# A change to a kernel

A Trainium2 kernel in raw Bass. Each change is traced through the code before it is run; then its result is given, and at the end why.

## The inputs

From the reference program:

~~~python
D_MODEL = 1024
BATCH = 1
SEQ = 256
DEPTH = 2
GRID_W = 64
EPS = 1e-6
Q_BLOCK = 128
ROPE_THETA = 10000.0
NEG_INF = -1e30
N_GROUPS = 4
GROUP_WIDTH = D_MODEL // N_GROUPS
MIX_WIDTH = N_GROUPS * GROUP_WIDTH
D_FF = 256 * ((8 * D_MODEL // 3 + 255) // 256)
NA_HEAD_DIM = 64
NA_HEADS = GROUP_WIDTH // NA_HEAD_DIM
NA_KH = 8
NA_KW = 16
MLA_HEADS = 4
MLA_V = GROUP_WIDTH // MLA_HEADS
MLA_NOPE = 64
MLA_ROPE = 32
MLA_Q_RANK = D_MODEL // 4
MLA_KV_RANK = D_MODEL // 8
DIFF_HEADS = 4
DIFF_V = GROUP_WIDTH // DIFF_HEADS
DIFF_QK = DIFF_V // 2
GQA_HEADS = 4
GQA_KV_HEADS = 2
GQA_DIM = GROUP_WIDTH // GQA_HEADS
T5_BUCKETS = 32
T5_MAX_DIST = 128
A_IN = 3 * NA_HEADS * NA_HEAD_DIM
B_IN = MLA_Q_RANK + MLA_KV_RANK + MLA_ROPE
C_IN = 3 * DIFF_HEADS * DIFF_V
D_IN = (GQA_HEADS + 2 * GQA_KV_HEADS) * GQA_DIM
IN_WIDTH = A_IN + B_IN + C_IN + D_IN
IN_SPLITS = [A_IN, A_IN + B_IN, A_IN + B_IN + C_IN]
DEPTH_2 = 1
HEAD_DIM = 64
RMS_EPS = 1e-6
NEG_INF_2 = -1e30
MOBA_TOPK = 3
def setup_inputs(seed=0):
    out = dict(first_inputs(seed))
    for name, value in second_inputs(seed + 1).items():
        if name != "x":
            out[name + "_2"] = value
    return out
def setup_inputs(seed=0):
    import zlib
    import numpy as np
    out = dict(_drawn_inputs(seed))
    spreads = {}
    factors = {'na_q_norm': 3.113,
     'na_k_norm': 3.04,
     'mla_q_lat_norm': 3.051,
     'mla_q_norm': 3.572,
     'mla_k_norm': 2.885,
     'diff_q_norm': 4.296,
     'diff_k_norm': 3.743,
     'gqa_q_norm': 3.563,
     'gqa_k_norm': 2.885,
     'ffn2_norm': 2.677,
     'pool_scale_2': 2.994,
     'sink_logits_2': 27.181}
    for name, (base, spread) in spreads.items():
        noise = np.random.default_rng([zlib.crc32(name.encode()), seed]).standard_normal(out[name].shape)
        drawn = base * np.exp(spread * noise) if base else spread * noise
        out[name] = __import__('jax').numpy.asarray(drawn.astype(out[name].dtype))
    for name, factor in factors.items():
        out[name] = (out[name] * factor).astype(out[name].dtype)
    return out
~~~

## The kernel

This version passes the check below. Parts that the changes do not touch are left out, as marked.

~~~python
from contextlib import ExitStack
import concourse.bass as bass
from concourse import mybir
F32 = mybir.dt.float32
F32R = mybir.dt.float32r
BF16 = mybir.dt.bfloat16
ALU = mybir.AluOpType
ACT = mybir.ActivationFunctionType
AX_X = mybir.AxisListType.X
P = 128
S = 256
T = S // P
D = 1024
DC = D // P
L = 2
# ... lines 16 to 25 left out
PW = W1
RING = 3
SLOT = 2048
SLOTS = 81
FFN1_AT, MIX_AT, FFN2_AT = 1, 34, 49
R_NA, R_MLA, R_DIFF, R_GQA, R_LAM, R_LI, R_1LI, NROW = 0, 128, 320, 384, 512, 640, 641, 642
K_FFN1, K_MIX, K_FFN2, K_BETA, K_QLAT, K_KVLAT, K_A, K_C, K_FINAL, NCOL = 0, 8, 16, 24, 32, 34, 35, 37, 39, 47
I_ID, I_MC, I_MS, I_GC, I_GS, I_NA, I_MB, I_MM, NCONST = 0, 128, 192, 256, 384, 512, 576, 832, 1088
ORDER = [("proj", 0), ("proj", 1), ("norm", "A"), ("proj", 4), ("prep", "A"), ("proj", 3), ("norm", "latent"),
         ("turn", "A"), ("prep", "latent"), ("proj", 5), ("score", 0), ("score", 1), ("latent", 0),
         ("proj", 6), ("norm", "C"), ("soft", 0), ("soft", 1), ("proj", 2), ("probs", 0), ("latent_up", 0),
         ("prep", "C"), ("probs", 1), ("pv", 0), ("norm", "B"), ("turn", "C"), ("pv", 1), ("score", 2),
         ("score", 3), ("soft", 2), ("soft", 3), ("proj", 9), ("prep", "B"), ("proj", 7), ("probs", 2),
         ("norm", "yA"), ("proj", 8), ("probs", 3), ("pv", 2), ("turn", "B"), ("pv", 3), ("norm", "D"),
         ("score", 4), ("score", 5), ("prep", "D"), ("soft", 4), ("probs", 4), ("pv", 4), ("soft", 5),
         ("probs", 5), ("pv", 5), ("score", 6), ("score", 7), ("turn", "D"), ("soft", 6), ("soft", 7),
         ("probs", 6), ("prep", "yA"), ("norm", "yB"), ("probs", 7), ("pv", 6), ("pv", 7), ("norm", "yC"),
         ("yturn", "A"), ("score", 8), ("score", 9), ("soft", 8), ("prep", "yB"), ("prep", "yC"),
         ("soft", 9), ("probs", 8), ("probs", 9), ("pv", 8), ("pv", 9), ("yturn", "B"), ("norm", "yD"),
         ("prep", "yD"), ("yturn", "C"), ("wout", "A"), ("wout", "B"), ("yturn", "D"), ("wout", "C"),
         ("wout", "D")]
UNITS = [("A", 0, 0), ("A", 1, 0), ("C", 0, 0), ("C", 0, 1), ("B", 0, 0), ("B", 1, 0), ("C", 1, 0), ("C", 1, 1),
         ("D", 0, 0), ("D", 1, 0)]
QKT = {"B": 1, "C": 0, "A": 0, "D": 1}
# ... lines 50 to 55 stand in the diff
ORDER2 = [("tproj", 0), ("tproj", 1), ("tproj", 3), ("zproj", 0), ("gate", 0), ("zproj", 4), ("pool", 0),
          ("tproj", 5), ("tproj", 4), ("tproj", 2), ("zproj", 1), ("tproj", 9), ("mixpool", 0), ("zproj", 2),
          ("xturn", 0), ("turn", "b"), ("gate", 1), ("score", 0), ("xturn", 1), ("zproj", 5), ("soft", 0), ("probs", 0), ("tproj", 7),
          ("xturn", 2), ("pv", 0), ("score", 1), ("score", 2), ("tproj", 6), ("xturn", 3), ("soft", 1), ("probs", 1), ("tproj", 8),
          ("tproj", 10), ("soft", 2), ("probs", 2), ("pv", 1), ("turn", "c"), ("pv", 2), ("score", 3),
          ("score", 4), ("split", 0), ("zproj", 3), ("gate", 2), ("soft", 3), ("probs", 3), ("branch", 0),
          ("branch", 1), ("soft", 4), ("probs", 4), ("branch", 2), ("pv", 3), ("pv", 4), ("gate", 3),
          ("score", 5), ("score", 6), ("gate", 4), ("soft", 5), ("yturn", "b"), ("branch", 3), ("split", 1),
          ("gate", 5), ("soft", 6), ("probs", 5), ("branch", 4), ("pv", 5), ("branch", 5), ("probs", 6),
          ("score", 7), ("gate", 6), ("branch", 6), ("soft", 7), ("probs", 7), ("gate", 7), ("pv", 6),
          ("pv", 7), ("branch", 7), ("yturn", "c"), ("split", 2), ("gate", 8), ("branch", 8), ("gate", 9),
          ("gate", 10), ("gate", 11), ("mout", 0), ("branch", 9), ("branch", 10), ("branch", 11),
          ("mout", 1), ("mout", 2), ("mout", 3), ("wout", 0), ("wout", 1), ("wout", 2), ("wout", 3)]
UNITS2 = [("b", 0, 0), ("b", 0, 1), ("b", 1, 0), ("b", 1, 1), ("c", 0, 0), ("c", 0, 1), ("c", 1, 0), ("c", 1, 1)]
TPROJ = [(AX_, PAX), (AX_ + 256, PAX + 256), (BQ, PBQ), (BQ + 256, PBQ + 256), (BK, PBK),
         (CQ, PCQ), (CQ + 256, PCQ + 256), (CK, PCK), (CK + 256, PCK + 256), (CV, PCV), (CV + 256, PCV + 256)]
ZPROJ = [AZ, AZ + 256, BZ, BZ + 256, CZ, CZ + 256]
HEAD = [0, 2, 1, 3]
TURN_FILLS = {"A": 2, "B": 4, "C": 2, "D": 2, "b": 3, "c": 4}
def number(order, pj0, tr0, fills_pj, fills_tr):
    pj, tr = {}, {}
    for step in order:
# ... lines 78 to 81 left out
def pj_fills(step):
    return {"proj": 1, "tproj": 1, "zproj": 1, "latent_up": 4, "gate": 1, "branch": 1}.get(step[0], 0)
# ... lines 84 to 87 left out
        return 1 if step[1] in "ABCD" else 2
    return {"latent": 2, "probs": 2, "pool": 2, "mixpool": 2, "xturn": 1}.get(step[0], 0)
def build(nc, a):
    with ExitStack() as ctx:
        def sb(name, shape, dt=F32):
            return ctx.enter_context(nc.sbuf_tensor(name, shape, dt))
        def sem(name):
            return ctx.enter_context(nc.semaphore(name))
# ... lines 96 to 101 left out
        proj = sb("proj", [P, T, PW])
# ... lines 103 to 123 left out
        raw = [sb(f"raw{i}", [P, SLOT]) for i in range(RING)]
        w_hi = [sb(f"w_hi{i}", [P, SLOT], F32R) for i in range(RING)]
        w_lo = [sb(f"w_lo{i}", [P, SLOT], F32R) for i in range(RING)]
        t5 = qkT[0][0:32, 0:3, :].rearrange("p c s -> p (c s)")
        ident = const[:, I_ID:I_ID + P]
        silu_buf = proj[:, 0, 0:512].rearrange("p (c s) -> p c s", c=2)
# ... lines 130 to 148 left out
        squares2 = proj[:, 1, 0:DC * S]
        acc = ctx.enter_context(nc.psum_tensor("acc", [P, 4, 512], F32))
        pj_all = ctx.enter_context(nc.psum_tensor("pj", [P, 2, 2, 256], F32))
        pj = [pj_all[:, i] for i in range(2)]
        tr = [ctx.enter_context(nc.psum_tensor(f"tr{i}", [P, 4, P], F32)) for i in range(2)]
        def accT(d):
            return acc[:, d // 2, d % 2 * S:d % 2 * S + S]
        def ffn_bank(parity, w):
            if parity == 0:
                return pj[w]
            return tr[w][:].rearrange("p (c a) b -> p c (a b)", c=2)
        def score_ps(u):
            return acc[:, 2 * (u % 2):2 * (u % 2) + 2, :].rearrange("p b (h k) -> p (b h) k", h=2)
        def col(l, at, n=1):
            return cols_buf[:, l, at:at + n]
        def handover_gain(hv, k):
            l, j = divmod(hv, 3)
            if j == 0 and hv:
                return gain2[:, l - 1, k:k + 1]
            return col(l, (K_FFN1, K_MIX, K_FFN2)[j] + k)
        def is_final(hv):
# ... lines 170 to 176 stand in the diff
        first_lo = [sem(f"first_lo{q}") for q in range(3)]
        x_in = [sem(f"x_in{q}") for q in range(4)]
        const_in, t5_in, t5_line, t5_out, t5_skew, out_done = map(
            sem, ("const_in", "t5_in", "t5_line", "t5_out", "t5_skew", "out_done"))
        rpb_skew = [sem(f"rpb_skew{l_}") for l_ in range(L)]
        ones_set, t5_full, out_set = map(sem, ("ones_set", "t5_full", "out_set"))
        x_set = sem("x_set")
        gain2_set = sem("gain2_set")
        hx_set, hl_set = sem("hx_set"), sem("hl_set")
        sqx_set, sqs_set, ss_full, mean_set, xr_set = map(sem, ("sqx_set", "sqs_set", "ss_full", "mean_set", "xr_set"))
        diag_set, rows_full, r_set = map(sem, ("diag_set", "rows_full", "r_set"))
        xn_set = sem("xn_set")
        acc_full = sem("acc_full")
        sumsq, out_ms, out_rstd = map(sem, ("sumsq", "out_ms", "out_rstd"))
        row_in, col_in, final_in = map(sem, ("row_in", "col_in", "final_in"))
        tables_in = sem("tables_in")
        gate_full, up_full, t_set, silu_set, prod_set, scaled_set, ahi_set, act_set = map(
            sem, ("gate_full", "up_full", "t_set", "silu_set", "prod_set", "scaled_set", "ahi_set", "act_set"))
        pj_full, pj_free = [[sem(f"pj_{w}{i}") for i in range(2)] for w in ("full", "free")]
        tr_full, tr_free = [[sem(f"tr_{w}{i}") for i in range(2)] for w in ("full", "free")]
        up_in, nab_in, t5_bias_in = map(sem, ("up_in", "nab_in", "t5_bias_in"))
# ... lines 198 to 221 left out
        for l_ in range(L):
            pj1[l_], tr1[l_], pj_end, tr_end = number(ORDER, pj_end, tr_end, pj_fills, tr_fills)
        pj_stop, tr_stop = [pj_end // L, pj_end], [tr_end // L, tr_end]
        pj2, tr2, _, _ = number(ORDER2, pj_end, tr_end, pj_fills, tr_fills)
        PREP_SET = [s[1] for s in ORDER if s[0] == "prep" and s[1][0] != "y"]
        YNORM_SET = [s[1][1] for s in ORDER if s[0] == "prep" and s[1][0] == "y"]
        U = len(UNITS)
        BH = 6
        def prep_no(l, name):
            return l * len(PREP_SET) + PREP_SET.index(name) + 1
        def ynorm_no(l, name):
            return l * len(YNORM_SET) + YNORM_SET.index(name) + 1
        def root_no(l, name):
            return l * len(ROOTS) + ROOTS.index(name) + 1
        def wait_tr_full(eng, f):
            eng.wait_ge(tr_full[f % 2], f // 2 + 1)
        def wait_tr_done(eng, first, n):
            for f in range(max(first, first + n - 2), first + n):
                eng.wait_ge(tr_free[f % 2], f // 2 + 1)
        def wait_pj_full(eng, f):
            eng.wait_ge(pj_full[f % 2], f // 2 + 1)
        def wait_pj_free(eng, f):
            eng.wait_ge(pj_free[f % 2], f // 2 + 1)
        def slot_width(r):
# ... lines 246 to 251 stand in the diff
        def piece(q):
            return slice(q * (SLOT // 4), (q + 1) * (SLOT // 4))
        TAIL_WIDTH = []
        for step in ORDER2:
            TAIL_WIDTH += {"tproj": [SLOT], "zproj": [SLOT], "gate": [SLOT], "branch": [SLOT // 2],
                           "wout": [SLOT]}.get(step[0], [])
        block = ctx.enter_context(nc.Block())
        @block.sync
        def _(sp):
            def colslot(pos, n=256):
                return raw[pos % RING][:, 0:DC * n].rearrange("p (c n) -> p c n", c=DC)
            def rowslot(pos):
                return raw[pos % RING][:].rearrange("p (c n) -> p c n", c=2)
            first_w = a["ffn1_w_gate"][0, :, 0:256].rearrange("(c p) n -> p c n", p=P)
            for q in range(4):
                two = slice(2 * q, 2 * q + 2)
                sp.dma_start(xT[:, two, :], a["xT"][:, two, :]).then_inc(x_in[q], 16)
# ... lines 269 to 275 stand in the diff
            def rows(w, l, r0):
                return w[bass.ds(l, 1), bass.ds(r0, 256), :].rearrange("o (c p) n -> p (o c) n", p=P)
            def ffn(l, base, wg, wu, wd, late=None):
                if (l, base) != (0, FFN1_AT):
                    load(colslot(base), cols(wg, l, 0), base, l)
                load(colslot(base + 1), cols(wu, l, 0), base + 1, l)
                with sp.Fori(0, FB // 2) as i:
                    for k in range(2):
                        pos = base + 2 + 3 * k
                        load(colslot(pos), cols(wg, l, i * 512 + (k + 1) * 256), pos, l, i)
                        load(colslot(pos + 1), cols(wu, l, i * 512 + (k + 1) * 256), pos + 1, l, i)
                        load(rowslot(pos + 2), rows(wd, l, i * 512 + k * 256), pos + 2, l, i)
                load(rowslot(base + 32), rows(wd, l, (FB - 1) * 256), base + 32, l)
            for l in range(L):
                ffn(l, FFN1_AT, a["ffn1_w_gate"], a["ffn1_w_up"], a["ffn1_w_down"])
                sp.wait_ge(rpb_skew[l], 16 * 8)
                sp.dma_start(bias_buf[:, 1536:3072], a["rpb_skewed"][l]).then_inc(nab_in, 16)
                if l == 0:
                    sp.wait_ge(t5_skew, 16)
                    sp.dma_start(t5_bias, a["t5_skewed"]).then_inc(t5_bias_in, 16)
                for r, (kind, k) in enumerate(MIX_SLOTS, MIX_AT):
                    if kind == "proj":
                        c0, n = IN_BLOCKS[k]
                        load(colslot(r, n), cols(a["w_in"], l, c0, n), r, l)
                    elif kind == "latent_up":
                        load(raw[r % RING][:, 0:slot_width(r)], a["mla_up"][l], r, l)
# ... lines 302 to 311 left out
            for kind, k in ORDER2:
# ... lines 313 to 318 left out
                elif kind == "branch":
                    w = a["w_proj_" + "abc"[k // 4] + "_2"][0]
                    tail_load(raw[r % RING][:, 0:1024].rearrange("p (c n) -> p c n", c=4), col_src(w, 256 * (k % 4)))
                elif kind == "wout":
                    tail_load(rowslot(r), a["w_out_2"][0][k * 256:(k + 1) * 256, :].rearrange("(c p) n -> p c n", p=P))
            for t in range(T):
                sp.wait_ge(out_set, t + 1)
                sp.dma_start(a["out"][0, t * P:(t + 1) * P, :], x_tok[:, t, :]).then_inc(out_done, 16)
            sp.wait_ge(out_done, 16 * T)
        @block.tensor
        def _(pe):
            def begin_tr(f):
                if f // 2:
                    pe.wait_ge(tr_free[f % 2], f // 2)
                return tr[f % 2]
            def begin_pj(f):
                if f // 2:
                    pe.wait_ge(pj_free[f % 2], f // 2)
                return pj[f % 2]
            pe.sem_inc(slot_begun, RING - 1)
            def product(out, lhs, rhs, first, last, begins=False, **kw):
                ins = pe.matmul(out, lhs[0], rhs[0], start=first, stop=False, **kw)
                if begins:
                    ins.then_inc(slot_begun, 1)
# ... lines 343 to 349 stand in the diff
                return lambda k, a0, a1: (views[0][:, k, a0:a1], views[1][:, k, a0:a1])
            def hT(k, a0=0, a1=S):
                return hT_hi[:, k, a0:a1], hT_lo[:, k, a0:a1]
            def sums(hv):
                pe.wait_ge(ones_set, 2)
                pe.wait_ge(sqs_set, hv + 1)
                for w, sq in enumerate((squares, squares2) if is_final(hv) else (squares,)):
                    c0 = 2 * (1 - w) if is_final(hv) else 0
                    for t in range(T):
                        ins = pe.matmul(acc[:, 0, c0 + t:c0 + t + 1], sq[:, t * P:(t + 1) * P], ones[:, 0:1],
                                        start=True, stop=True)
                ins.then_inc(ss_full, 1)
            def root_rows(n, tiles):
                pe.wait_ge(diag_set, n)
                pe.matmul(acc[:, 1, 0:tiles * P], ones[:], diag[:, 0:tiles, :].rearrange("p t q -> p (t q)"),
                          start=True, stop=True).then_inc(rows_full, 1)
            def begin_hi_first(hv, outs, pairs, weights_ready):
                for k in range(DC):
                    weights_ready(k)
                    pe.wait_ge(hx_set, hv * DC + k + 1)
                    for g in range(2):
                        (s0, m0), (s1, m1) = pairs(g, k)[0:2]
                        ins = pe.matmul(outs[g], s0, m0, start=(k + g == 0), stop=False, skip_group_check=True)
                        if k + g == 0:
                            ins.then_inc(slot_begun, 1)
                        pe.matmul(outs[g], s1, m1, start=False, stop=False, skip_group_check=True)
                for k in range(DC):
                    pe.wait_ge(hl_set, hv * DC + k + 1)
                    for g in range(2):
                        s2, m2 = pairs(g, k)[2]
                        ins = pe.matmul(outs[g], s2, m2, start=False, stop=(k == DC - 1), skip_group_check=True)
                return ins
            def gate_first(hv, r, l):
                bank, wv = ffn_bank(0, 0), weights(r, DC, 256)
                def weights_ready(k):
# ... lines 385 to 391 stand in the diff
                begin_hi_first(hv, [bank[:, g, :] for g in range(2)], pairs, weights_ready).then_inc(gate_full, 1)
            def proj_first(hv, f, r, l):
# ... lines 394 to 400 stand in the diff
                begin_hi_first(hv, [bank[:, g, :] for g in range(2)], pairs, weights_ready).then_inc(pj_full[f % 2], 1)
            def ffn_slot(bank, r, l, full, i=None, between=lambda: None):
                wv = slot(r, l, i)
                for c in range(2):
                    for k in range(DC):
                        ins = product(bank[:, c, :], wv(k, c * P, (c + 1) * P), hT(k), k == 0, k == DC - 1,
                                      begins=(c == 0 and k == 0))
                    if c == 0:
                        between()
                ins.then_inc(full, 1)
            def down(r, b, ready, l, i=None, first=False, last=False):
                wv = slot(r, l, i, 2, 1024)
                pe.wait_ge(act_set, ready)
                for d in range(DC):
                    for c in range(2):
                        ins = product(accT(d), wv(c, d * P, (d + 1) * P), [v[:, b % 2, c, :] for v in (act_hi, act_lo)],
                                      first and c == 0 and d % 2 == 0, last and c == 1, begins=(c + d == 0),
                                      skip_group_check=True)
                    if last and d % 2:
                        ins.then_inc(acc_full, 1)
            def row_roots(hv):
                return sum(1 for h in range(hv + 1) if h % 3 != 1)
            def ffn(n, l, base, hv):
# ... lines 424 to 426 left out
                def blocks(pos, b, i, begun=lambda: None, first=False):
                    ffn_slot(ffn_bank(b % 2, 0), pos, l, gate_full, i, begun)
                    ffn_slot(ffn_bank(b % 2, 1), pos + 1, l, up_full, i)
                    down(pos + 2, b - 1, (i * 2 if i is not None else 0) + (g0 + b), l, i, first)
# ... lines 431 to 467 left out
            def turn_probs(u, f0, nh, nk, ready=None):
                for m in range(2):
                    if ready is not None:
# ... lines 471 to 503 left out
            for l in range(L):
                u0, pj_, tr_ = l * U, pj1[l], tr1[l]
                ffn(2 * l, l, FFN1_AT, 3 * l)
                if l == 0:
                    pe.wait_ge(const_in, 16)
                for step in ORDER:
                    kind, k = step
                    if step == ORDER[0]:
                        proj_first(3 * l + 1, pj_[step], SLOT_OF[step], l)
                    elif step == ORDER[1]:
                        token_proj(pj_[step], SLOT_OF[step], l, IN_BLOCKS[k][1], lambda: sums(3 * l + 1))
                    elif kind == "proj":
                        token_proj(pj_[step], SLOT_OF[step], l, IN_BLOCKS[k][1])
                    elif kind == "latent":
                        pe.wait_ge(prep_set, prep_no(l, "latent"))
                        f0 = tr_[step]
                        bank = begin_tr(f0)
                        for j in range(4):
                            ins = pe.transpose(bank[:, j, :], proj[:, j % 2, B0 + j // 2 * P:B0 + (j // 2 + 1) * P], ident)
                        ins.then_inc(tr_full[f0 % 2], 1)
                        bank = begin_tr(f0 + 1)
                        for t in range(T):
                            ins = pe.transpose(bank[:, t, :], proj[:, t, B0 + 256:B0 + 384], ident)
# ... lines 527 to 533 stand in the diff
                            bank = begin_pj(f).rearrange("p a b -> p (a b)")
                            for c in (range(2) if n < 2 else [2]):
                                w0, w1 = (c * 384, (c + 1) * 384) if c < 2 else (768, 1280)
                                ins = product(bank[:, 0:w1 - w0], [v[:, c, t * P:(t + 1) * P] for v in (br_hi, br_lo)],
                                              [v[:, w0:w1] for v in up], c != 1, c != 0, begins=(n + c == 0))
                            ins.then_inc(pj_full[f % 2], 1)
                    elif kind == "turn":
                        pe.wait_ge(prep_set, prep_no(l, k))
                        f0 = tr_[step]
                        if k == "A":
                            turn_blocks(f0, pair_blocks(proj, A0, 4), P)
                        elif k == "B":
                            turn_blocks(f0, [[qk_b[:, t, j * 96:(j + 1) * 96] for t in range(T)] for j in range(8)], 96)
                        elif k == "C":
                            turn_blocks(f0, pair_blocks(proj, C0, 4), P)
                        else:
                            turn_blocks(f0, pair_blocks(proj, D0, 2) + doubled(), P)
                    elif kind == "score":
                        m, t, hf = UNITS[k]
                        if k == 0 or UNITS[k - 1][0] != m:
                            wait_tr_done(pe, tr_[("turn", m)], TURN_FILLS[m])
                        buf = qkT[QKT[m]]
                        tok = slice(t * P, (t + 1) * P)
                        def qk(h):
                            if m == "B":
# ... lines 559 to 566 left out
                    elif kind == "probs":
                        m, t, hf = UNITS[k]
                        if m == "C":
                            pe.wait_ge(prob_set, 4 * l + sum(u[0] == "C" for u in UNITS[:k + 1]))
# ... lines 571 to 573 left out
                    elif kind == "pv":
                        m, t, hf = UNITS[k]
                        f0 = tr_[("probs", k)]
                        if m != "B" and UNITS[k - 1][0] != m:
                            f = pj_[("proj", {"A": 2, "C": 7, "D": 9}[m])]
                            pe.wait_ge(pj_free[f % 2], f // 2 + 1)
                        def v(h, kt):
                            if m == "B":
                                return v_b[:, kt, h * 64:(h + 1) * 64]
                            c0 = {"A": A0 + 512 + HEAD[h] * 64, "C": C0 + 512 + (hf + 2 * h) * 64,
                                  "D": D0 + 384 + HEAD[h] // 2 * 64}[m]
                            return proj[:, kt, c0:c0 + 64]
# ... lines 586 to 590 left out
                    elif kind == "wout":
                        first, last = step == MIX_SLOTS[-4], step == MIX_SLOTS[-1]
                        if first:
                            pe.wait_ge(y_set, u0 + U)
                        r, f = SLOT_OF[step], tr_[("yturn", k)]
# ... lines 596 to 611 left out
            for step in ORDER2:
# ... lines 613 to 635 left out
                elif kind == "pool":
# ... lines 637 to 639 left out
                    for m in range(2):
                        f = tr2[step] + m
                        bank = begin_tr(f)[:].rearrange("p (g a) b -> p g (a b)", g=2)
                        for g in range(2):
                            for kt in range(T):
                                gg = 2 * m + g
                                ins = pe.matmul(bank[:, g, :], proj[:, kt, PAX + gg * P:PAX + (gg + 1) * P],
# ... lines 647 to 657 left out
                elif kind == "turn":
# ... lines 659 to 661 left out
                    if k == "b":
                        pe.wait_ge(k_twice_set, 1)
                        turn_blocks(tr2[step], pair_blocks(proj, PBQ, 4) + doubled(), P)
                    else:
                        turn_blocks(tr2[step], pair_blocks(proj, PCQ, 4) + pair_blocks(proj, PCK, 4), P)
# ... lines 667 to 681 left out
                elif kind == "pv":
# ... lines 683 to 688 left out
                    def v(h, kt):
                        c0 = PBV + hf * 64 if m == "b" else PCV + (4 * hf + HEAD[h]) * 64
                        return proj[:, kt, c0:c0 + 64]
# ... lines 692 to 702 left out
                elif kind == "wout":
# ... lines 704 to 708 left out
        def _(act):
            def look_ahead(r, l, i=None):
                round_slot(r + 2, l, i)
            def round_slot(r, l, i=None, width=None):
                w = width or slot_width(r)
                act.wait_ge(raw_in[r % RING], loads(r, l, i))
                act.wait_ge(slot_begun, number_of(r, l, i))
                act.activation(w_hi[r % RING][:, 0:w], raw[r % RING][:, 0:w], ACT.Copy).then_inc(hi_set, 1)
# ... lines 717 to 732 left out
            def copy_rows(hv):
                n = sum(1 for h in range(hv + 1) if h % 3 != 1)
# ... lines 735 to 741 left out
            def ffn(n, l, base, hv):
# ... lines 743 to 747 left out
                def block_(pos, b, i):
                    look_ahead(pos, l, i)
                    look_ahead(pos + 1, l, i)
                    silu((i * 2 if i is not None else 0) + (g0 + b + 1))
# ... lines 752 to 765 left out
            def copy_fills(f0, n, dst, rows=P, gain=None, l=0):
                for m in range(n):
                    wait_tr_full(act, f0 + m)
                    by = {} if gain is None else {"scale": col(l, gain + m)}
# ... lines 770 to 772 left out
            def squares_of(l, name):
# ... lines 774 to 778 left out
                if name in ("latent", "yA", "yB", "yD"):
                    at = STAT[name][0]
                    if name == "latent":
                        wait_evac([pj_[("proj", 3)], pj_[("proj", 4)]])
                        parts = [(proj[:, t, B0 + c0:B0 + c0 + n], 2 * j + t)
# ... lines 784 to 793 left out
                else:
                    if name == "B":
# ... lines 796 to 801 left out
                    else:
                        blocks, c0, n = {"A": ((0, 1), A0, 512), "C": ((5, 6), C0, 512), "D": ((8, 9), D0, 384)}[name]
                        fills = sorted(pj_[("proj", b)] for b in blocks)
                        wait_evac(fills)
                        src = proj[:, :, c0:c0 + n]
# ... lines 807 to 826 left out
            def evacuate(f, c0, w):
                wait_pj_full(act, f)
                for t in range(T):
                    ins = act.activation(proj[:, t, c0:c0 + w], pj[f % 2][:, t, 0:w], ACT.Copy, scale=xr[:, t:t + 1])
# ... lines 831 to 834 left out
            for q in range(4):
# ... lines 836 to 839 left out
                act.activation(w_hi[1][:, piece(q)], raw[1][:, piece(q)], ACT.Copy).then_inc(
                    first_hi[q] if q < 3 else hi_set, 1)
# ... lines 842 to 844 left out
            for l in range(L):
# ... lines 846 to 857 left out
                for step in ORDER:
                    kind, k = step
                    if kind == "proj":
                        c0, w = IN_BLOCKS[k]
                        look_ahead(SLOT_OF[step], l)
                        if step == ORDER[0]:
# ... lines 864 to 875 left out
                    elif kind == "latent_up":
                        look_ahead(UP_AT, l)
# ... lines 878 to 889 left out
                    elif kind == "turn":
                        copy_fills(tr_[step], TURN_FILLS[k], qkT[QKT[k]], 96 if k == "B" else P,
                                   {"A": K_A, "C": K_C}.get(k), l)
                    elif kind == "norm":
# ... lines 894 to 897 left out
                    elif kind == "wout":
                        if step != ORDER[-1]:
                            look_ahead(SLOT_OF[step], l)
                    elif kind == "score":
                        m = UNITS[k][0]
                        u = u0 + k
                        scale = {"A": None, "B": 96 ** -0.5, "C": None, "D": 0.125}[m]
                        if scale is None:
# ... lines 906 to 924 left out
            for step in ORDER2:
                kind, k = step
                if kind in ("tproj", "zproj", "gate", "branch", "wout"):
# ... lines 928 to 961 left out
                    act.wait_ge(g_set, k + 1)
                    act.activation(gate_buf[k % 3], gate_buf[k % 3], ACT.Sigmoid).then_inc(g_sig, 1)
                elif kind == "mout":
                    act.wait_ge(merged, 9 + k)
                    act.activation(hT_hi[:, 2 * k:2 * k + 2, :], mT[:, 2 * k:2 * k + 2, :], ACT.Copy).then_inc(bh_set, 1)
            for f in (tr2[("yturn", "c")], tr2[("yturn", "c")] + 1):
                wait_tr_full(act, f)
            act.dma_start(final_row, a["final_norm_g_2"].unsqueeze(0).to_broadcast((P, D))).then_inc(final_in, 16)
            for t in range(T):
                act.wait_ge(x_set, 4 * 3 * L + t + 1)
                act.activation(square_out[t][:].rearrange("p a b c -> p (a b c)"), x_tok[:, t, :], ACT.Square,
                               accum_out=stat[:, t:t + 1]).then_inc(sumsq, 1)
        @block.vector
        def _(dve):
            count = {}
            bh = [0]
            def step_(ins, s=vec):
                count[s] = count.get(s, 0) + 1
                ins.then_inc(s, 1)
                dve.wait_ge(s, count[s])
            def mean_root(name, inv, post=None):
# ... lines 983 to 989 stand in the diff
                dve.tensor_tensor(w_lo[r % RING][:, 0:w], raw[r % RING][:, 0:w], w_hi[r % RING][:, 0:w].bitcast(F32),
                                  ALU.subtract).then_inc(lo_set, 1)
            def add_pair(hv, q, scale):
                two = slice(2 * q, 2 * q + 2)
                dve.wait_ge(acc_full, 4 * (hv - 1) + q + 1)
                dve.scalar_tensor_tensor(xT[:, two, :], acc[:, q, :].rearrange("p (c s) -> p c s", c=2), scale,
                                         xT[:, two, :], ALU.mult, ALU.add).then_inc(x_set, 1)
            def low_half(hv, k):
                dve.wait_ge(hx_set, hv * DC + k + 1)
                dve.scalar_tensor_tensor(hT_lo[:, k, :], xT[:, k, :], handover_gain(hv, k), hT_hi[:, k, :].bitcast(F32),
                                         ALU.mult, ALU.subtract).then_inc(hl_set, 1)
            def sum_chunks(hv):
                before = sum(9 if is_final(h) else 1 for h in range(hv))
                for sq in (squares2, squares) if is_final(hv) else (squares,):
                    before += 8 if sq is squares2 else 1
                    dve.wait_ge(sqx_set, before)
                    step_(dve.tensor_tensor(sq[:, 0:1024], sq[:, 0:1024], sq[:, 1024:2048], ALU.add))
                    step_(dve.tensor_tensor(sq[:, 0:512], sq[:, 0:512], sq[:, 512:1024], ALU.add))
                    ins = dve.tensor_tensor(sq[:, 0:256], sq[:, 0:256], sq[:, 256:512], ALU.add)
                    if sq is squares:
                        ins.then_inc(sqs_set, 1)
                    else:
                        step_(ins)
            def take_over(hv, r, l, scale):
# ... lines 1014 to 1021 left out
                rest_of_slot(r, l)
# ... lines 1023 to 1038 left out
            def wait_rows(hv):
                dve.wait_ge(r_set, sum(1 for h in range(hv + 1) if h % 3 != 1))
# ... lines 1041 to 1048 left out
            def scale_gate(b, ready, before):
                if before is not None:
# ... lines 1051 to 1053 left out
            def gated(b, ready):
# ... lines 1055 to 1062 left out
                dve.tensor_tensor(act_lo[:, b % 2], silu_buf, act_hi[:, b % 2].bitcast(F32), ALU.subtract
                                  ).then_inc(act_set, 1)
            def ffn(n, l, base, hv):
# ... lines 1066 to 1079 left out
                def block_(pos, b, i):
                    ready = (i * 2 if i is not None else 0) + (g0 + b + 1)
                    look_ahead(pos, l, i)
                    scale_gate(b, ready, (i * 2 if i is not None else 0) + (g0 + b))
# ... lines 1084 to 1093 left out
            def groups_of(name):
                src, groups = {"A": (proj[:, :, A0:A0 + 512], 8), "B": (qk_b, 8), "C": (proj[:, :, C0:C0 + 512], 16),
                               "D": (proj[:, :, D0:D0 + 384], 6), "yA": (hn[:, :, 0:256], 1), "yB": (hn[:, :, 256:512], 1),
# ... lines 1097 to 1132 left out
            def copy_twice(c0, signal):
                for t in range(T):
                    kv = proj[:, t, c0:c0 + 128].rearrange("p (n d) -> p n d", n=2)
# ... lines 1136 to 1149 left out
            def gain_out_y(l, f0, gain, pieces):
                for m in pieces:
                    bh[0] += 1
                    dve.wait_ge(bh_set, bh[0])
                    for c in range(2):
                        j = 2 * m + c
                        ins = dve.scalar_tensor_tensor(
                            hT_lo[:, j, :], tr[(f0 + m) % 2][:, 2 * c:2 * c + 2, :].rearrange("p a b -> p (a b)"),
                            col(l, gain + j), hT_hi[:, j, :].bitcast(F32), ALU.mult, ALU.subtract)
                    ins.then_inc(tr_free[(f0 + m) % 2], 1)
            dve.wait_ge(col_in, 16)
            for q in range(4):
# ... lines 1162 to 1165 left out
                else:
                    dve.wait_ge(hi_set, 1)
                dve.tensor_tensor(w_lo[1][:, piece(q)], raw[1][:, piece(q)], w_hi[1][:, piece(q)].bitcast(F32),
                                  ALU.subtract).then_inc(first_lo[q] if q < 3 else lo_set, 1)
            rest_of_slot(2, 0)
# ... lines 1171 to 1173 left out
            for l in range(L):
# ... lines 1175 to 1184 left out
                step_(dve.tensor_tensor(lam[:, 2:3], lam[:, 1:2], lam[:, 0:1], ALU.subtract))
                step_(dve.tensor_tensor(lam[:, 2:3], lam[:, 2:3], row[:, R_LI:R_LI + 1], ALU.subtract))
                take_over(3 * l + 1, FFN1_AT + 34, l, 0.5)
                for step in ORDER:
                    kind, k = step
                    if kind == "proj":
                        look_ahead(SLOT_OF[step], l)
                        if step == ORDER[0]:
                            means(3 * l + 1)
                    elif kind == "norm":
                        mean_squares(l, k)
                    elif kind == "prep":
                        if k == "latent":
                            dve.wait_ge(rstd_set, root_no(l, k))
                            at = STAT[k][0]
                            for j, (c0, n) in enumerate(((B0, 256), (B0 + 256, 128))):
                                c = proj[:, :, c0:c0 + n]
                                r = stat[:, at + 2 * j:at + 2 * j + 2].unsqueeze(2).to_broadcast((P, T, n))
                                step_(dve.tensor_tensor(c, c, r, ALU.mult), prep_set if j else vec)
                        elif k in ("A", "C"):
                            normalize(l, k, prep_set)
                        elif k == "B":
# ... lines 1207 to 1216 left out
                    elif kind == "latent":
                        for m in range(2):
# ... lines 1219 to 1221 left out
                            for c in range(2 - m):
                                g = (K_QLAT + c) if m == 0 else K_KVLAT
                                ins = dve.scalar_tensor_tensor(
                                    br_lo[:, 2 * m + c, :], tr[f % 2][:, 2 * c:2 * c + 2, :].rearrange("p a b -> p (a b)"),
                                    col(l, g), br_hi[:, 2 * m + c, :].bitcast(F32), ALU.mult, ALU.subtract)
                            ins.then_inc(tr_free[f % 2], 1)
                    elif kind == "latent_up":
                        look_ahead(UP_AT, l)
                    elif kind == "score":
                        m, t, hf = UNITS[k]
                        u = u0 + k
                        if m == "A":
# ... lines 1234 to 1236 left out
                        for h in range(2):
# ... lines 1238 to 1240 left out
                            if m in ("A", "C"):
                                if m == "A":
# ... lines 1243 to 1245 left out
                                step_(dve.scalar_tensor_tensor(sc, ps, 0.125 if m == "A" else 32 ** -0.5, b,
                                                               ALU.mult, ALU.add))
                                step_(dve.tensor_reduce(mx, sc, AX_X, ALU.max, negate=True), max_set)
                            else:
                                step_(dve.tensor_reduce(mx, ps, AX_X, ALU.max, negate=True))
                                step_(dve.tensor_scalar(mx, mx, 96 ** -0.5 if m == "B" else 0.125, None, ALU.mult), max_set)
# ... lines 1252 to 1254 left out
                    elif kind == "wout":
                        if step != ORDER[-1]:
                            look_ahead(SLOT_OF[step], l)
# ... lines 1258 to 1271 left out
                    elif kind == "pv":
# ... lines 1273 to 1282 left out
                        elif m == "B":
# ... lines 1284 to 1291 left out
            def tail_ahead():
                nonlocal r
                if r + 2 <= len(TAIL_WIDTH):
                    rest_of_slot(r + 2, L, None, TAIL_WIDTH[r + 1])
                r += 1
            for step in ORDER2:
                kind, k = step
                if kind in ("tproj", "zproj", "gate", "branch", "wout"):
# ... lines 1300 to 1306 left out
                if kind == "zproj":
# ... lines 1308 to 1314 left out
                    dve.sem_inc(z_set, 1)
                    if step == ORDER2[3]:
                        normed_residual(L - 1)
                elif kind == "gate":
# ... lines 1319 to 1322 left out
                    dve.sem_inc(g_set, 1)
# ... lines 1324 to 1338 left out
                elif kind == "score":
# ... lines 1340 to 1350 left out
                    if m == "b":
# ... lines 1352 to 1355 left out
                        step_(dve.tensor_tensor(sinkx[:, k % 2, :].rearrange("p (b i) -> p b i", b=2), sink, mx2, ALU.subtract))
# ... lines 1357 to 1383 left out
                elif kind == "split":
                    bh[0] += 1
                    dve.wait_ge(bh_set, bh[0])
                    dve.tensor_tensor(br_lo, zT[:, k], br_hi.bitcast(F32), ALU.subtract).then_inc(br_set, 1)
# ... lines 1388 to 1398 left out
                elif kind == "mout":
# ... lines 1400 to 1402 left out
                    dve.tensor_tensor(hT_lo[:, two, :], mT[:, two, :], hT_hi[:, two, :].bitcast(F32), ALU.subtract
# ... lines 1404 to 1419 left out
        def _(pool):
# ... lines 1421 to 1425 left out
            def root_x(hv):
                n = 4 if is_final(hv) else 2
                pool.wait_ge(mean_set, hv + 1)
                pool.tensor_tensor(xr[:, 0:n], xr[:, 0:n], half[:, 0:n], ALU.pow).then_inc(xr_set, 1)
            root_x(0)
            pool.wait_ge(t5_line, 2)
            pool.dma_start(a["t5_line"], scratch[0:4, 0:512]).then_inc(t5_out, 16)
            pool.wait_ge(t5_out, 16)
            pool.dma_start(a["t5_skewed"].rearrange("p h j -> h p j"),
                           bass.AP(tensor=a["t5_line"].tensor, offset=127, ap=[[512, 4], [-1, P], [1, 384]])
                           ).then_inc(t5_skew, 16)
            for l in range(L):
                for r in range(2):
                    for h in range(4):
                        pool.wait_ge(lo_set, 8 + 8 * l + 4 * r + h)
                        rpb = a["na_rpb"]
                        src = bass.AP(tensor=rpb.tensor, offset=((l * 4 + HEAD[h]) * 15 + 5 - r) * 31 + 15,
                                      ap=[[31, 6], [-1, GRID], [1, GRID]])
                        dst = a["rpb_skewed"][l, r * GRID:(r + 1) * GRID, h * 384:(h + 1) * 384]
                        pool.dma_start(dst.rearrange("p (j k) -> j p k", j=6), src).then_inc(rpb_skew[l], 16)
            pool.wait_ge(tables_in, 16)
            def root(l, name):
# ... lines 1448 to 1453 stand in the diff
                pool.wait_ge(nab_in, 16 * (l + 1))
# ... lines 1455 to 1462 stand in the diff
                        pool.tensor_copy(qk_b[:, :, 384:768].rearrange("p t (h d) -> p t h d", h=4)[:, :, :, 64:96],
                                         proj[:, :, B0 + 384:B0 + 416].unsqueeze(2).to_broadcast((P, T, 4, 32))
                                         ).then_inc(krope_set, 1)
                    root(l, name)
                root_x(3 * l + 2)
            root_x(3 * L)
            for t in range(T):
                pool.wait_ge(out_ms, t + 1)
                pool.tensor_tensor(stat[:, t:t + 1], stat[:, t:t + 1], half[:, 0:1], ALU.pow).then_inc(out_rstd, 1)
def constants():
    import numpy as np
    f = np.float32
    pos = np.arange(S)
    const = np.zeros((P, NCONST), f)
    const[:, I_ID:I_ID + P] = np.eye(P, dtype=f)
    def angles(p):
        inv = np.exp(-np.log(10000.0).astype(f) * np.arange(0, 32, 2, dtype=f) / f(32)).astype(f)
        return p.astype(f)[:, None] * inv[None, :]
    seq, row, col = angles(pos), angles(pos // GRID), angles(pos % GRID)
    def cosines(*angs):
        return np.concatenate([np.concatenate([np.cos(g), np.cos(g)], 1) for g in angs], 1)
# ... lines 1484 to 1548 left out
~~~

## The check

Each version is built for the chip and then run in the instruction-level simulator with its race detector on. The run must end, and the outputs must be finite and agree with the reference within bounds. A version can fail by a data race, a semaphore race, a deadlock, NaN or inf, wrong values, a read of memory that it has not written, or a refusal by the build. The simulator fills memory that was never written with NaN and refuses most reads of bytes that still belong to an earlier tile.

## Change 1, to the kernel above

~~~diff
--- before.py
+++ after.py
@@ -50,6 +50,8 @@
 MIX_SLOTS = [step for step in ORDER if step[0] in ("proj", "latent_up", "wout")]
 SLOT_OF = {step: MIX_AT + n for n, step in enumerate(MIX_SLOTS)}
 UP_AT = SLOT_OF[("latent_up", 0)]
+POOL_STEPS = [("proj", 4), ("proj", 5), ("proj", 2), ("proj", 9), ("proj", 7), ("proj", 8), ("wout", "A"), ("wout", "B")]
+POOL_SLOTS = sorted(SLOT_OF[step] for step in POOL_STEPS)
 ROOTS = [step[1] for step in ORDER if step[0] == "norm"]
 STAT = {"A": (2, 16), "B": (18, 16), "C": (34, 32),
         "D": (66, 12), "latent": (78, 4), "yA": (82, 2), "yB": (84, 2), "yC": (86, 8), "yD": (94, 2)}
@@ -170,7 +172,7 @@
             return hv in (3, 6)
         raw_in = [sem(f"raw_in{i}") for i in range(RING)]
         hi_set = sem("hi_set")
-        lo_set = sem("lo_set")
+        lo_set, lo_pool = sem("lo_set"), sem("lo_pool")
         slot_begun = sem("slot_begun")
         first_in = [sem(f"first_in{q}") for q in range(3)]
         first_hi = [sem(f"first_hi{q}") for q in range(3)]
@@ -246,6 +248,16 @@
             return {SLOT_OF[("proj", 4)]: DC * 160, UP_AT: 2 * 384 + 512}.get(r, SLOT)
         def number_of(r, l, i=None):
             return l * SLOTS + r if i is None else l * SLOTS + i * (2 * RING) + r
+        def pool_no(r, l):
+            return l * len(POOL_SLOTS) + sum(p <= r for p in POOL_SLOTS)
+        def wait_low(eng, r, l, i=None):
+            if r < 1 and l:
+                r, l = r + SLOTS, l - 1
+            if l < L and r in POOL_SLOTS:
+                eng.wait_ge(lo_pool, pool_no(r, l))
+            else:
+                n = RING + number_of(r, l) - (pool_no(r, l) if l < L else pool_no(0, L))
+                eng.wait_ge(lo_set, n if i is None else i * (2 * RING) + n)
         def loads(r, l, i=None):
             n = l * (SLOTS // RING) + (r + 2) // RING
             return (n if i is None else n + i * 2) * 16
@@ -269,7 +281,7 @@
                 sp.dma_start(colslot(1)[:, two, :], first_w[:, two, :]).then_inc(first_in[q] if q < 3 else raw_in[1], 16)
             sp.sem_inc(lo_set, RING)
             def load(slot_view, src, r, l, i=None):
-                sp.wait_ge(lo_set, number_of(r, l, i))
+                wait_low(sp, r - RING, l, i)
                 sp.dma_start(slot_view, src).then_inc(raw_in[r % RING], 16)
             def cols(w, l, c0, n=256):
                 return w[bass.ds(l, 1), :, bass.ds(c0, n)].rearrange("o (c p) n -> p (o c) n", p=P)
@@ -343,7 +355,7 @@
                 pe.matmul(out, lhs[0], rhs[1], start=False, stop=False, **kw)
                 return pe.matmul(out, lhs[1], rhs[0], start=False, stop=last, **kw)
             def slot(r, l, i=None, chunks=DC, n=256):
-                pe.wait_ge(lo_set, number_of(r, l, i) + RING)
+                wait_low(pe, r, l, i)
                 return weights(r, chunks, n)
             def weights(r, chunks, n):
                 views = [w[r % RING][:, 0:chunks * n].rearrange("p (c n) -> p c n", c=chunks) for w in (w_hi, w_lo)]
@@ -385,7 +397,7 @@
                     if hv == 0 and k % 2 == 0 and k < 6:
                         pe.wait_ge(first_lo[k // 2], 1)
                     elif hv == 0 and k == 6 or hv and k == 0:
-                        pe.wait_ge(lo_set, number_of(r, l) + RING)
+                        wait_low(pe, r, l)
                 def pairs(g, k):
                     w, h = wv(k, g * P, (g + 1) * P), hT(k)
                     return (w[0], h[0]), (w[1], h[0]), (w[0], h[1])
@@ -394,7 +406,7 @@
                 bank, wv = begin_pj(f), weights(r, DC, 256)
                 def weights_ready(k):
                     if k == 0:
-                        pe.wait_ge(lo_set, number_of(r, l) + RING)
+                        wait_low(pe, r, l)
                 def pairs(g, k):
                     w, h = wv(k, 0, 256), hT(k, g * P, (g + 1) * P)
                     return (h[0], w[0]), (h[0], w[1]), (h[1], w[0])
@@ -527,7 +539,7 @@
                         ins.then_inc(tr_full[(f0 + 1) % 2], 1)
                     elif kind == "latent_up":
                         wait_tr_done(pe, tr_[("latent", 0)], 2)
-                        pe.wait_ge(lo_set, number_of(UP_AT, l) + RING)
+                        wait_low(pe, UP_AT, l)
                         up = [w[UP_AT % RING] for w in (w_hi, w_lo)]
                         for n in range(4):
                             f, t = pj_[step] + n, n % 2
@@ -983,7 +995,8 @@
                 at, n = STAT[name]
                 step_(dve.tensor_scalar(stat[:, at:at + n], stat[:, at:at + n], inv, EPS, ALU.mult, ALU.add), ms_set)
             def look_ahead(r, l, i=None):
-                rest_of_slot(r + 2, l, i)
+                if r + 2 not in POOL_SLOTS or l == L:
+                    rest_of_slot(r + 2, l, i)
             def rest_of_slot(r, l, i=None, width=None):
                 w = width or slot_width(r)
                 dve.wait_ge(hi_set, number_of(r, l, i))
@@ -1448,6 +1461,11 @@
                 at, n = STAT[name]
                 pool.wait_ge(ms_set, root_no(l, name))
                 pool.tensor_tensor(stat[:, at:at + n], stat[:, at:at + n], half[:, 0:n], ALU.pow).then_inc(rstd_set, 1)
+            def rest_of_slot(r, l):
+                w = slot_width(r)
+                pool.wait_ge(hi_set, number_of(r, l))
+                pool.tensor_tensor(w_lo[r % RING][:, 0:w], raw[r % RING][:, 0:w], w_hi[r % RING][:, 0:w].bitcast(F32),
+                                   ALU.subtract).then_inc(lo_pool, 1)
             for l in range(L):
                 if l:
                     root_x(3 * l)
@@ -1455,8 +1473,14 @@
                 nb = bias_buf[:, 1536:3072].rearrange("p (g k) -> p g k", k=GRID)
                 mask = const[:, I_NA:I_NA + GRID].unsqueeze(1).to_broadcast((P, 24, GRID))
                 pool.tensor_tensor(nb, nb, mask, ALU.add).then_inc(nab_set, 1)
-                root_x(3 * l + 1)
-                for name in ROOTS:
+                for step in ORDER:
+                    kind, name = step
+                    if step in MIX_SLOTS and SLOT_OF[step] + 2 in POOL_SLOTS:
+                        rest_of_slot(SLOT_OF[step] + 2, l)
+                    if step == ORDER[0]:
+                        root_x(3 * l + 1)
+                    if kind != "norm":
+                        continue
                     if name == "B":
                         f = pj1[l][("proj", 4)]
                         pool.wait_ge(pj_free[f % 2], f // 2 + 1)
~~~

### Trace

1. Hunks in order.
 - `POOL_STEPS`, `POOL_SLOTS`: a new list of weight slots.
 - `lo_pool`: one new semaphore beside `lo_set`.
 - `pool_no`, `wait_low`: count arithmetic for both semaphores.
 - `load` on SP: waits `wait_low(sp, r - RING, l, i)` before overwriting `raw[r % 3]`.
 - `slot`, `gate_first`, `proj_first`, `latent_up` on PE: `wait_low` before reading `w_lo`.
 - DVE `look_ahead`: skips slots in `POOL_SLOTS`.
 - Pool: its own `rest_of_slot`, writing `w_lo` from `raw` and `w_hi`, incrementing `lo_pool`.
 - Pool layer loop: walks `ORDER` instead of `ROOTS`; `root_x(3 * l + 1)` comes after the first `rest_of_slot`.

2. Slot numbers. `MIX_SLOTS` in `ORDER` gives proj 0, 1, 4, 3, 5, 6, 2 = 34..40, latent_up = 41, proj 9, 7, 8 = 42, 43, 44, wout A..D = 45..48. This meets `FFN2_AT` = 49. `POOL_SLOTS` is therefore [36, 38, 40, 42, 43, 44, 45, 46], eight per layer.

3. Is each slot's low half made exactly once, in order? Pool fires at a step whose slot plus 2 is listed: 34→36, 36→38, 38→40, 40→42, 41→43, 42→44, 43→45, 44→46. That is all eight, ascending. DVE skips exactly those and keeps 35→37, 37→39, 39→41, 45→47, 46→48, 47→49; slot 35 is `take_over(3 * l + 1, FFN1_AT + 34, ...)`. FFN1 look-aheads end near 35, and FFN2 ones start above 46, so the skip does not catch them. The tail's `tail_ahead` calls `rest_of_slot` directly. Coverage closes.

4. Do the `lo_set` counts agree? SP adds 3 at the start.
 - Slot 1: 3 + 1 - 0 = 4, one DVE increment.
 - Slot 37: 3 + 37 - 1 = 39; DVE has done 1..35 and 37, 36 + 3 = 39.
 - Slot 41: 3 + 41 - 3 = 41; DVE has done 38, plus 3.
 - Slot 49: 3 + 49 - 8 = 44; DVE has done 41, plus 3.
 - Layer 1, slot 34: 3 + 115 - 8 = 110; DVE has done 73 + 34 = 107, plus 3.
 - Tail slot 1: 3 + 163 - 16 = 150; DVE has done 147, plus 3.
 All agree. For `lo_pool`, slot 46 waits 8 in layer 0 and 16 in layer 1, the last increment of each.

5. Do SP's shifted indices go wrong at layer edges or in `Fori`? Layer 0, load 2: r = -1, l = 0, so the wait is 3 - 1 = 2, met by `sp.sem_inc(lo_set, RING)`. Layer 1, load 1: r = -2 becomes 79 of layer 0, 3 + 79 - 8 = 74, DVE's 71 + 3. In the layer 1 FFN1 loop load 3 gives r = 0, becoming 81 of layer 0: 76 + 6i. At i = 0 that is slot 81; at i = 4 it is 100, and slot 24 of layer 1 is 3 + 73 + 24 = 100. The FFN2 loop's smallest r is 48, not in `POOL_SLOTS`, so no Pool wait carries an `i`. Load 49 looks at slot 46 through `lo_pool` 8; load 50 at slot 47, 3 + 47 - 8 = 42. For a tail load through `load`, slot 1 maps to 79 of layer 1: 3 + 160 - 16 = 147, correct. `tail_load`'s own body is left out.

6. Can Pool's new write race? It writes `w_lo[r % 3]` and reads `raw`, `w_hi` after `pool.wait_ge(hi_set, number_of(r, l))`. ACT raised `hi_set` after waiting on `raw_in` and on `slot_begun` ≥ the same number. For slot 36, `slot_begun` = 36 means 2 + 34 begun, so the first matmul of slot 34 has completed; the Trainium skill (TensorE) says matmuls start and complete in program order, so slot 33's reads of buffer 0 are over. DVE's earlier write there preceded those reads through `lo_set`. The new writer is ordered after both.

7. The reverse: can ACT or DVE overwrite buffer 0 for slot 39 while Pool still works on 36? ACT waits `slot_begun` ≥ 39, so slot 37 has begun. PE passed slot 36 before it, and slot 36 waited on `lo_pool` 1, set on Pool's completion. DVE's write of 39 waits `hi_set` 39, behind ACT. SP's load of 39 waits on `lo_pool` 1 directly. With five consecutive Pool slots, 42..46, the same chain holds: slot 45 shares buffer 0 with 42, and `hi_set` 45 needs slot 43 begun, hence 42 finished.

8. Does Pool, in program order, block itself? At proj 0 it waits for `hi_set` 36 before `root_x(3 * l + 1)`. ACT does `look_ahead(34)` as the first act of that step, needing only slot 34 begun. PE slot 34 waits on `lo_set`, a `pj` bank and `hx_set`, the handover before `xr`. `xr` is needed by `evacuate`, which comes after ACT's look-ahead. So slot 36 does not depend on that root. `mean_set` then comes from PE's `sums` inside proj 1, whose slot 35 is DVE's.

9. Later steps: does a root queued before a rest close a cycle? Root A, before slot 38's rest, waits `ms_set` from DVE's norm A, earlier in `ORDER`; slot 38's reader is proj 5. Root yA precedes the rest for 46, whose reader is wout B, far later, and yA needs pv 0 and pv 1 only, already passed. Root B precedes the rest for 44 and needs latent_up, slot 41, a DVE slot, plus `pj_free` of proj 4. Pool's rest for 43 stands at latent_up, ahead of norm B. Each edge points to an earlier step.

10. Pool's opening: the `rpb` waits reach `lo_set` 8 + 8 + 4 + 3 = 23, while FFN1 of layer 0 alone brings 36 without Pool's slots. `nab_in` precedes slot 36, but SP issues that DMA before the mix loads and waits only on `rpb_skew[l]`. No cycle.

11. Did DVE lose an order it got from `hi_set`? It has no such wait between slots 41 and 47. Visible DVE work there has its own: prep waits on `rstd_set`, and `gain_out_y` on `bh_set`. ACT copies those yturn fills after their full signals, and PE issued the transposes after proj 8, so the overwrite of `hT_lo` follows its projection reads. The waits of prob and pv on DVE are partly left out and are not judged.

12. Operand legality. `raw`, `w_hi`, `w_lo` are all SBUF, 128 partitions; the width is 1280 for slot 36 and 2048 for the others, inside `SLOT`. GpSimd has elementwise add/subtract in fp32 and cannot access PSUM. The `F32R` output is the view DVE used; the Trainium skill does not say whether GpSimd differs there. Pool's cores each use their own partitions, and PE waits on the completion increment.

13. Weighing. Counts match at every edge tried, every slot has one producer, and the Pool queue follows `ORDER`. The riskiest new access is Pool's read and write of a ring buffer later refilled by ACT, DVE and SP; PE's `wait_low` before a slot's matmuls closes it for ACT and DVE, and `wait_low(sp, r - RING, l, i)` for the DMA. Residual risk lies in an unprinted order that DVE's removed waits supplied. A pass is forecast.

Verdict before the run: it passes the check (chance of passing: 84 in 100).

### Result

The version passed the check. It also gave the right result on a Trainium2 chip.

## Why change 1 passed

A near version failed with a data race:

~~~text
RaceCondition: Single-core race (core 0)
WRITE(raw0) without proper synchronization with prior op READ(raw0) which is DVE instruction #31, but this WRITE is only synchronized with DVE instructions through #29. The current op is SDMA packets on HWDGE queue of SP (qSPDynamicHW) engines 0,1,2,3,4,5,6,7,8,9,10,11,12,13,14,15 (#15 on engine 0).
Prior Instruction I-9435 : DVE TensorTensor wait:S[hi_set]>=6 out=[dt.float32r@w_lo0_set:[[2048, 128], [1, 2048]]] in=[dt.float32@raw0_set:[[2048, 128], [1, 2048]], dt.float32@w_hi0_set:[[2048, 128], [1, 2048]]] op=AluOpType.subtract  update:S[lo_set]++1
[cut]
~~~

From that version to this one:

~~~diff
--- before.py
+++ after.py
@@ -252,12 +252,10 @@
             return l * len(POOL_SLOTS) + sum(p <= r for p in POOL_SLOTS)
         def wait_low(eng, r, l, i=None):
-            if r < 1:
+            if r < 1 and l:
                 r, l = r + SLOTS, l - 1
-            if l < 0:
-                return
             if l < L and r in POOL_SLOTS:
                 eng.wait_ge(lo_pool, pool_no(r, l))
             else:
-                n = number_of(r, l) - (pool_no(r, l) if l < L else pool_no(0, L))
+                n = RING + number_of(r, l) - (pool_no(r, l) if l < L else pool_no(0, L))
                 eng.wait_ge(lo_set, n if i is None else i * (2 * RING) + n)
         def loads(r, l, i=None):
@@ -282,4 +280,5 @@
                 sp.dma_start(xT[:, two, :], a["xT"][:, two, :]).then_inc(x_in[q], 16)
                 sp.dma_start(colslot(1)[:, two, :], first_w[:, two, :]).then_inc(first_in[q] if q < 3 else raw_in[1], 16)
+            sp.sem_inc(lo_set, RING)
             def load(slot_view, src, r, l, i=None):
                 wait_low(sp, r - RING, l, i)
~~~

The riskiest place is SP's refill in the first layer's `Fori`: `load(colslot(pos), ...)` with `pos` = 3 calls `wait_low(sp, 0, 0, i)`. Now `if r < 1 and l:` leaves r = 0, l = 0, so `n` = 3 + 0 - 0 and the wait is `lo_set` ≥ 3 + 6i. On trip i = 1 that load is slot 9 into raw0; the wait is 9, which is `sp.sem_inc(lo_set, RING)` plus the DVE increments of slots 1 to 6, so slot 6's read of raw0 is over.

The near version rewrote r = 0 to 81, l = -1 and reached `return`. No wait was emitted, on any trip. The message fits: the prior read is the DVE subtract with `S[hi_set]>=6` on `raw0_set`, hence slot 6, and the write comes from `qSPDynamicHW`. The overwriting load is likely slot 9; the message does not name it. SP's preceding load, slot 8, waited only for slot 5's low half, which fits synchronisation stopping short of that read.

The deciding rule, from the code, is that a refill must wait for slot r - 3's low half on every trip; the message confirms it. The added `RING` matches SP's initial increment.

The trace in hindsight. Steps 5 to 7 decided it: counts agree and each ring reuse is ordered. Step 5 tried load 2 of layer 0 and the layer 1 loop, but not layer 0's load 3 on trip 1, the wait the near version lost; the general agreement of counts covers it only by implication. Step 8 is false in "needing only slot 34 begun": `round_slot` also waits `raw_in[r % RING]`, for slot 36's load. That load waits on slot 33, so no cycle follows. The other counts recount correctly. Step 11 leans partly on left-out lines for the prob and pv waits, and step 5 leaves `tail_load` unseen; the simulator pass settles both for the checker. The correct chip run supports GpSimd's `F32R` write in step 12.

To carry over. When a helper derives a ring buffer's wait from a shifted slot index, evaluate its boundary index inside the hardware loop on a trip after the first, since an exemption meant for the first fill is applied to every trip.
